# A change to a kernel

A Trainium2 kernel in raw Bass. Each change is traced through the code before it is run; then its result is given, and at the end why.

## The inputs

From the reference program:

~~~python
D_MODEL = 1024
BATCH = 1
SEQ = 256
DEPTH = 2
HEAD_DIM = 64
N_HEADS_A = 4
DIFF_DIM = HEAD_DIM // 2
N_HEADS_B = 4
N_HEADS_C = 4
N_HEADS_D = 4
BRANCH_WIDTH = 4 * HEAD_DIM
N_BRANCHES = 4
ROPE_THETA = 500000.0
ROPE_FRACTION = 4
Q_BLOCK = 128
DILATED_PATTERNS = ((128, 1), (512, 4), (2048, 16))
D_FF = 2048
CONV_WIDTH = 3
LN_EPS = 1e-5
DEEPNORM_ALPHA = (2.0 * DEPTH) ** 0.25
DEEPNORM_BETA = (8.0 * DEPTH) ** -0.25
kernel_name = 'hybrid_gated_parallel_mixers_deepnorm'
_drawn_inputs = setup_inputs
def setup_inputs(seed: int = 0) -> dict:
    key = jax.random.key(seed)
    ks = jax.random.split(key, 24)
    f32 = jnp.float32
    n = lambda k, shape: jax.random.normal(k, shape, dtype=f32)
    in_cols = 12 * BRANCH_WIDTH + N_HEADS_D + N_BRANCHES * D_MODEL
    x = n(ks[0], (BATCH, SEQ, D_MODEL))
    c = n(ks[1], (BATCH, D_MODEL))
    positions = (jnp.arange(SEQ, dtype=jnp.int32)[None, :]
                 + jax.random.randint(ks[2], (BATCH, 1), 0, 1024, dtype=jnp.int32))
    return {
        'x': x,
        'c': c,
        'positions': positions,
        'w_ada': n(ks[3], (DEPTH, D_MODEL, 6 * D_MODEL)) * D_MODEL ** -0.5,
        'b_ada': 0.02 * n(ks[4], (DEPTH, 6 * D_MODEL)),
        'w_in': n(ks[5], (DEPTH, D_MODEL, in_cols)) * D_MODEL ** -0.5,
        'lam_q1': 0.1 * n(ks[6], (DEPTH, DIFF_DIM)),
        'lam_k1': 0.1 * n(ks[7], (DEPTH, DIFF_DIM)),
        'lam_q2': 0.1 * n(ks[8], (DEPTH, DIFF_DIM)),
        'lam_k2': 0.1 * n(ks[9], (DEPTH, DIFF_DIM)),
        'subln_g': 1.0 + 0.02 * n(ks[10], (DEPTH, HEAD_DIM)),
        'forget_b': 4.0 + 0.5 * n(ks[11], (DEPTH, N_HEADS_D)),
        'w_branch': n(ks[12], (DEPTH, N_BRANCHES, BRANCH_WIDTH, D_MODEL)) * BRANCH_WIDTH ** -0.5,
        'w_o': n(ks[13], (DEPTH, D_MODEL, D_MODEL)) * D_MODEL ** -0.5 * DEEPNORM_BETA,
        'ln1_g': 1.0 + 0.02 * n(ks[14], (DEPTH, D_MODEL)),
        'ln1_b': 0.02 * n(ks[15], (DEPTH, D_MODEL)),
        'w_up': n(ks[16], (DEPTH, D_MODEL, 2 * D_FF)) * D_MODEL ** -0.5,
        'conv_w': n(ks[17], (DEPTH, CONV_WIDTH, 2 * D_FF)) * CONV_WIDTH ** -0.5,
        'conv_b': 0.02 * n(ks[18], (DEPTH, 2 * D_FF)),
        'w_down': n(ks[19], (DEPTH, D_FF, D_MODEL)) * D_FF ** -0.5 * DEEPNORM_BETA,
        'ln2_g': 1.0 + 0.02 * n(ks[20], (DEPTH, D_MODEL)),
        'ln2_b': 0.02 * n(ks[21], (DEPTH, D_MODEL)),
    }
def setup_inputs(seed=0):
    import zlib
    import numpy as np
    out = dict(_drawn_inputs(seed))
    spreads = {}
    factors = {'b_ada': 2.748,
     'lam_q1': 8.0,
     'lam_k1': 8.0,
     'lam_q2': 5.157,
     'lam_k2': 8.0,
     'subln_g': 22.23,
     'forget_b': 26.592,
     'conv_b': 7.64}
    for name, (base, spread) in spreads.items():
        noise = np.random.default_rng([zlib.crc32(name.encode()), seed]).standard_normal(out[name].shape)
        drawn = base * np.exp(spread * noise) if base else spread * noise
        out[name] = __import__('jax').numpy.asarray(drawn.astype(out[name].dtype))
    for name, factor in factors.items():
        out[name] = (out[name] * factor).astype(out[name].dtype)
    return out
~~~

## The kernel

This version passes the check below. Parts that the changes do not touch are left out, as marked.

~~~python
import math
from contextlib import ExitStack
import numpy as np
import concourse.bass as bass
from concourse import mybir
ALU = mybir.AluOpType
ACT = mybir.ActivationFunctionType
AX_X = mybir.AxisListType.X
F32 = mybir.dt.float32
F32R = mybir.dt.float32r
I32 = mybir.dt.int32
P = 128
D = 1024
SEQ = 256
DEPTH = 2
RB = SEQ // P
KT = D // P
DFF = 2048
FT = 2 * DFF // P
HD = 64
BW = 4 * HD
NBR = 4
EPS = 1e-5
ALPHA = (2.0 * DEPTH) ** 0.25
NEG = -1e30
GATE0 = 12 * BW + 4
CA, CC = 4, 8
THETA = 500000.0
RAW = 4
SPLIT = 3
# ... lines 31 to 39 stand in the diff
    if _w in ADA_STEPS:
        STREAM.append(("ada", ADA_STEPS.index(_w)))
NSTREAM = len(STREAM)
AT = {u: n for n, u in enumerate(STREAM)}
# ... lines 44 to 54 stand in the diff
    return u - 5 if 5 <= u < 21 else None
def small_bank_uses():
    uses = [("x", 0, j) for j in range(4)]
    for u in range(UNITS):
        i = score_head(u)
        if i is not None:
            uses += [("s", i, j) for j in range(2 if HEADS[i][0] == "A" else 1)]
        if u in QK_AFTER:
            uses += [("qk", QK_AFTER[u], j) for j in range(2)]
        if u in OT_AFTER:
            uses += [("o", OT_AFTER[u], 0)]
        if u in ADA_AFTER:
            uses += [("ada", ADA_AFTER[u], 0)]
        if u == U_UP - 1:
            uses += [("x", 1, j) for j in range(4)]
    return uses
SMALL = small_bank_uses()
NSMALL = len(SMALL)
S_AT = {k: n for n, k in enumerate(SMALL)}
PRE_SMALL = 6
assert NSMALL % 2 == 0
SCORES = [k for k in SMALL if k[0] == "s"]
K_AT = {k[1:]: n for n, k in enumerate(SCORES)}
NSC = len(SCORES)
PROBS = 5
def prob_slot(i, j):
    return i % 4 if j == 0 else 4
# ... lines 82 to 89 left out
C_LI = C_FREQ + CA + CC
NCONST = C_LI + 2 * DEPTH
def constants():
    t = np.zeros((P, NCONST), np.float32)
    t[:, C_IDN:C_IDN + P] = np.eye(P)
    q = np.arange(P)[:, None]
    for blk, base in ((0, 0), (1, P)):
        k = np.arange(P * (blk + 1))[None, :]
        dist = q + P * blk - k
        put = slice(base, base + P * (blk + 1))
        t[:, C_STRICT:C_STRICT + 3 * P][:, put] = np.where(dist > 0, 0.0, NEG)
        t[:, C_CAUSAL:C_CAUSAL + 3 * P][:, put] = np.where(dist >= 0, 0.0, NEG)
        count = sum(((dist >= 0) & (dist % dil == 0) & (dist <= window)).astype(int)
                    for window, dil in ((128, 1), (512, 4), (2048, 16)))
        t[:, C_DIL:C_DIL + 3 * P][:, put] = np.where(count > 0, np.log(np.maximum(count, 1)), NEG)
    for jt in range(RB):
        j = np.arange(P)[:, None] + P * jt
        t[:, C_NU + SEQ * jt:C_NU + SEQ * (jt + 1)] = np.where(j <= np.arange(SEQ)[None, :], -1.0, 0.0)
    t[:, C_FREQ:C_FREQ + CA] = np.float32(THETA) ** (-2.0 * np.arange(CA, dtype=np.float32) / (2 * CA))
    t[:, C_FREQ + CA:C_FREQ + CA + CC] = np.float32(THETA) ** (-2.0 * np.arange(CC, dtype=np.float32) / (2 * CC))
    for l in range(DEPTH):
        li = 0.8 - 0.6 * math.exp(-0.3 * l)
        t[:, C_LI + l] = li
        t[:, C_LI + DEPTH + l] = 1.0 - li
    return t
ENDS = {u: n for (u, t), n in MM_AT.items()}
PLAIN = [u for u in range(UNITS) if u not in ENDS]
NPLAIN = len(PLAIN)
def unit_end(u):
    if u < 0:
        return u == -1, 0
    return (True, ENDS[u] + 1) if u in ENDS else (False, PLAIN.index(u) + 1)
ONE = 1
class Own:
    def __init__(self, eng, sem, per_layer):
        self.eng, self.sem, self.per_layer = eng, sem, per_layer
        self.before, self.n, self.layer = 0, 0, 0
    def mark(self, ins):
        ins.then_inc(self.sem, 1)
        self.n += 1
        return self.n
    def after(self, n):
        self.eng.wait_ge(self.sem, self.layer * self.per_layer + (self.before + n))
    def link(self, ins):
        self.after(self.mark(ins))
    def enter(self, layer):
        self.before, self.n, self.layer = self.n, 0, layer
    def leave(self):
        assert self.n == self.per_layer, (self.sem, self.n)
ACT_OWN, DVE_OWN = 24, 216
def build(nc, x, c, positions, w_ada, b_ada, w_in, lam_q1, lam_k1, lam_q2, lam_k2, subln_g, forget_b, w_branch, w_o,
          ln1_g, ln1_b, w_up, conv_w, conv_b, w_down, ln2_g, ln2_b, table, out):
    with ExitStack() as ctx:
        def sb(name, shape, dt=F32):
            return ctx.enter_context(nc.sbuf_tensor(name, shape, dt))
        def sem(name):
            return ctx.enter_context(nc.semaphore(name))
        raw = sb("raw", [P, RAW, 2048])
        w_hi = sb("w_hi", [P, SPLIT, 2048], F32R)
        w_lo = sb("w_lo", [P, SPLIT, 2048], F32R)
        xr = sb("xr", [P, RB, D])
        h_hi = sb("h_hi", [P, KT, SEQ], F32R)
        h_lo = sb("h_lo", [P, KT, SEQ], F32R)
        br_hi = sb("br_hi", [P, KT, SEQ], F32R)
        br_lo = sb("br_lo", [P, KT, SEQ], F32R)
# ... lines 155 to 165 left out
        act_hi = sb("act_hi", [P, 16, SEQ], F32R)
        act_lo = sb("act_lo", [P, 16, SEQ], F32R)
        v_a = sb("v_a", [P, RB, BW])
        v_c = sb("v_c", [P, RB, BW])
        v_of = {"A": v_a, "B": v_b, "C": v_c, "D": v_d}
        with ExitStack() as phase:
            h_f32 = phase.enter_context(nc.sbuf_tensor("h_f32", [P, KT, SEQ], F32))
# ... lines 173 to 196 left out
        sc_col = sb("sc_col", [P, KT])
        sc_tmp = sb("sc_tmp", [P, 2, KT])
        b_col = sb("b_col", [P, 96])
        mod = sb("mod", [P, 4, KT])
        cv_rows = sb("cv_rows", [P, P])
        cv = sb("cv", [P, P])
        wf = sb("wf", [P, DEPTH * KT, 4])
        wf_hi = sb("wf_hi", [P, KT, 4], F32R)
        wf_lo = sb("wf_lo", [P, KT, 4], F32R)
        f_b = sb("f_b", [P, DEPTH, 4])
        f_v = sb("f_v", [P, RB, 4])
        f_l = sb("f_l", [P, RB, 4])
# ... lines 209 to 240 left out
        hi_ready, lo_ready = sem("hi_ready"), sem("lo_ready")
        unit_done = sem("unit_done")
# ... lines 243 to 250 left out
        h_hi_ready, h_lo_ready = sem("h_hi_ready"), sem("h_lo_ready")
        rope_ready = sem("rope_ready")
        f_ready, lf_ready, wf_ready = sem("f_ready"), sem("lf_ready"), sem("wf_ready")
# ... lines 254 to 260 left out
        m_hi_ready, m_lo_ready = sem("m_hi_ready"), sem("m_lo_ready")
        half_ready, acc_ready, mod_ready = sem("half_ready"), sem("acc_ready"), sem("mod_ready")
        cv_ready, base_ready, conv_ready = sem("cv_ready"), sem("base_ready"), sem("conv_ready")
        tanh_ready, prod_ready = sem("tanh_ready"), sem("prod_ready")
        act_hi_ready, act_lo_ready = sem("act_hi_ready"), sem("act_lo_ready")
# ... lines 266 to 273 left out
        ada_v, in_v, o_v, up_v, down_v = (ktiles(w) for w in (w_ada, w_in, w_o, w_up, w_down))
# ... lines 275 to 279 left out
        def _(sp):
# ... lines 281 to 289 left out
                    sp.wait_ge(acc_ready if w % 2 else half_ready, layer * 12 + (4 + w // 2 + 1))
            sp.dma_start(tab[:, :], table).then_inc(small_in, 16)
            sp.dma_start(c_rows[:, :], c.rearrange("b (k p) -> (b k) p", p=P)).then_inc(small_in, 16)
            sp.dma_start(b_rows[:, :], b_ada.rearrange("l (k p) -> (l k) p", p=P)).then_inc(small_in, 16)
            for a in range(PRE_ADA):
                if a >= RAW:
                    sp.wait_ge(acc_ready if a % 2 else half_ready, (a - RAW) // 2 + 1)
                sp.dma_start(wide(a % RAW), ada_v[:, 4 * (a % 2):4 * (a % 2) + 4,
                                                  512 * (a // 2):512 * (a // 2) + 512]).then_inc(raw_in[a % RAW], 16)
            with sp.Fori(0, DEPTH) as l:
                k_d = [sp.snap(l * KT + 4 * i) for i in range(2)]
                k_f = [sp.snap(l * 2 * KT + 4 * i) for i in range(4)]
                for n, (kind, w) in enumerate(STREAM):
                    slot = n % RAW
                    dst = wide(slot)
                    if kind == "ada":
                        chunk, half = w // 4, w % 4
                        col = (D * (chunk + 2) if chunk < 4 else D * (chunk - 4)) + 512 * (half // 2)
                        k0 = k_d[half % 2] if chunk < 4 else (DEPTH - 1) * KT + 4 * (half % 2)
                        src = ada_v[:, bass.ds(k0, 4), col:col + 512] if chunk < 4 else ada_v[:, k0:k0 + 4, col:col + 512]
                    elif w < U_GATE:
                        col = IN_BLOCKS[w // 2][0]
                        src = in_v[:, bass.ds(k_d[w % 2], 4), col:col + 512]
                    elif w < U_BR:
                        col = GATE0 + 512 * ((w - U_GATE) // 2)
                        src = in_v[:, bass.ds(k_d[w % 2], 4), col:col + 512]
                    elif w < U_O:
# ... lines 317 to 331 stand in the diff
            sp.wait_ge(x_done, ONE + 2 * DEPTH)
            sp.dma_start(out.rearrange("b (r p) d -> p (b r) d", p=P), xr[:, :, :]).then_inc(out_done, 16)
            sp.wait_ge(out_done, 16)
        @block.gpsimd
        def _(pool):
            pool.memset(nhalf[:, :], -0.5).then_inc(nhalf_ready, 1)
            pool.dma_start(xr[:, :, :], x.rearrange("b (r p) d -> p (b r) d", p=P)).then_inc(x_in, 16)
            pool.dma_start(pos_i[:, :], positions.rearrange("b (r p) -> p (b r)", p=P),
                           allow_slow_non_contiguous=True).then_inc(x_in, 16)
            for i, v in enumerate((lam_q1, lam_k1, lam_q2, lam_k2)):
                pool.dma_start(lam_in[:, i, :, :], v.partition_broadcast(P)).then_inc(x_in, 16)
            pool.dma_start(sub_g[:, :, :], subln_g.partition_broadcast(P)).then_inc(x_in, 16)
            pool.dma_start(f_b[:, :, :], forget_b.partition_broadcast(P)).then_inc(x_in, 16)
            pool.dma_start(wf[:, :, :], in_v[:, :, 12 * BW:12 * BW + 4]).then_inc(x_in, 16)
            pool.wait_ge(nhalf_ready, 1)
            def power(layer, k, n):
                pool.wait_ge(var_ready, layer * 3 + (k + 1))
                pool.tensor_tensor(rstd[:, 0:n], ve[:, 0:n], nhalf[:, 0:n], ALU.pow).then_inc(rstd_ready, 1)
            def row(t, layer, lo, n):
                return t[bass.ds(layer, 1), lo:lo + n].rearrange("l n -> (l n)").partition_broadcast(P)
            with pool.Fori(0, DEPTH) as l:
                pool.wait_ge(x_done, l * 2 + ONE)
                pool.dma_start(cv_rows[0:96, :], conv_w.rearrange("l t (k p) -> (l t k) p", p=P)[
                    bass.ds(l * 96, 96), :]).then_inc(cv_in, 16)
                pool.dma_start(cv_rows[96:128, :], conv_b.rearrange("l (k p) -> (l k) p", p=P)[
                    bass.ds(l * 32, 32), :]).then_inc(cv_in, 16)
# ... lines 358 to 368 left out
        def _(act):
            own = Own(act, act_own, ACT_OWN)
            act.sem_inc(pt_ready, ONE)
            act.wait_ge(s_full, 1)
            act.activation(sc_tmp[:, 0, :], small[0][:, 0:KT], ACT.Copy).then_inc(pre_act, 1)
            act.activation(sc_tmp[:, 1, :], small[0][:, 0:KT], ACT.Tanh, scale=0.5).then_inc(s_free[0], 1)
# ... lines 375 to 381 left out
            with act.Fori(0, DEPTH) as l:
# ... lines 383 to 390 left out
                def modulate(which):
                    act.wait_ge(mod_ready, l * 8 + (4 if which == 0 else 8))
                    for j in range(4):
# ... lines 394 to 405 left out
                        act.activation(h_hi[:, 2 * j:2 * j + 2, :], h_f32[:, 2 * j:2 * j + 2, :],
                                       ACT.Copy).then_inc(h_hi_ready, 1)
                def mm_wait(u, t=0):
                    n = MM_AT[(u, t)]
                    act.wait_ge(mm_full, l * NMM + (ONE + n + 1))
                    return mm[n % 2], mm_free[n % 2]
                def projections(b):
                    bank, free = mm_wait(2 * b + 1)
                    if b == 5:
                        act.wait_ge(s_full, l * NSMALL + (PRE_SMALL + S_AT[("qk", "A", 1)] + 1))
                    where = [(v_a, q_T[0]), (k_T[0], v_b), (v_c, q_T[1]), (k_T[1], v_d)]
                    for half in range(2):
                        src = bank[:, 2 * half:2 * half + 2, :]
                        if b < 4:
                            dst = where[b][half]
                            scale = 0.125 if dst in (q_T[0], q_T[1]) else 1.0
                            ins = act.activation(dst[:, :, :], src, ACT.Copy, scale=scale)
                        else:
                            ins = act.activation(qk_rows[:, :, half, :], src, ACT.Copy)
# ... lines 425 to 429 left out
                def softplus_log(src, dst):
                    own.link(act.activation(dst, src, ACT.Abs))
                    own.link(act.activation(dst, dst, ACT.Exp, scale=-1.0))
                    act.activation(dst, dst, ACT.Ln, bias=1.0).then_inc(log_ready, 1)
                def head_first(i):
                    b, h = HEADS[i]
                    if b == "B":
                        act.wait_ge(z_ready, l * 4 + (h + 1))
                        k = K_AT[(i, 0)]
                        softplus_log(probs[:, prob_slot(i, 0), :], soft[:, h % 2, :])
                        return
                    for j in range(2 if b == "A" else 1):
# ... lines 442 to 459 left out
                def qk_T(b):
                    s = 0 if b == "A" else 1
                    for j in range(2):
# ... lines 463 to 465 left out
                        act.activation(dst[:, :, :], small[k % 2][:, :].rearrange("p (t q) -> p t q", t=2), ACT.Copy,
                                       scale=0.125 if (b, j) == ("C", 0) else 1.0).then_inc(s_free[k % 2], 1)
# ... lines 468 to 470 left out
                    act.wait_ge(s_full, l * NSMALL + (PRE_SMALL + k + 1))
                    act.activation(br_hi[:, 2 * n:2 * n + 2, :], small[k % 2][:, :].rearrange("p (t q) -> p t q", t=2),
                                   ACT.Copy).then_inc(br_hi_ready, 1)
                def merged_hi(dt):
                    act.wait_ge(merged_ready, l * KT + (dt + 1))
                    act.activation(h_hi[:, dt, :], gated[:, dt % 2, 0, :], ACT.Copy, scale=0.5).then_inc(m_hi_ready, 1)
                def conv_base(m):
                    bank, _ = mm_wait(U_UP + 2 * m + 1)
                    if m >= 2:
                        act.wait_ge(act_lo_ready, l * 4 + m // 2)
                    y = (y_a, y_g)[m % 2]
                    for t in range(4):
                        f = 16 * (m % 2) + 4 * (m // 2) + t
                        act.activation(y[:, t, :], bank[:, t, :], ACT.Identity, bias=cv[:, 96 + f:97 + f],
                                       scale=cv[:, 64 + f:65 + f]).then_inc(base_ready, 1)
                def ffn_tanh(j):
                    act.wait_ge(conv_ready, l * 4 + (j + 1))
                    act.activation(th[:, :, :], y_a[:, :, :], ACT.Tanh, scale=0.5).then_inc(tanh_ready, 1)
                def ffn_hi(j):
                    act.wait_ge(prod_ready, l * 4 + (j + 1))
                    act.activation(act_hi[:, 4 * j:4 * j + 4, :], y_g[:, :, :], ACT.Copy).then_inc(act_hi_ready, 1)
                hi(0)
                hi(1)
                hi(2)
                modulate(0)
                hi(3)
# ... lines 497 to 511 stand in the diff
                        probs_T(s - 9)
                    if 0 <= s - 7 < 16:
                        head_second(s - 7)
                    if 0 <= s - 6 < 16:
                        head_first(s - 6)
                    if s - 1 in OT_AFTER:
                        branch_hi(OT_AFTER[s - 1])
                    if U_BR < s <= U_BR + 4:
                        merged_hi(2 * (s - U_BR - 1))
                        merged_hi(2 * (s - U_BR - 1) + 1)
                    if s == U_UP:
                        modulate(1)
# ... lines 524 to 533 stand in the diff
            own = Own(dve, dve_own, DVE_OWN)
            dve.sem_inc(lo_ready, ONE)
            own.link(dve.memset(ones[:, :], 1.0))
            def ada_unit(slot, half, buf):
                for k in range(4):
                    wk = wide(slot)[:, k, :]
                    sc = sc_col[:, 4 * half + k:4 * half + k + 1]
                    if half == 0 and k == 0:
                        ins = dve.tensor_scalar(acc[:, buf, :], wk, sc, None, ALU.mult)
                    else:
                        ins = dve.scalar_tensor_tensor(out=acc[:, buf, :], in0=wk, scalar=sc, in1=acc[:, buf, :],
                                                       op0=ALU.mult, op1=ALU.add)
                    if k < 3:
                        own.link(ins)
                    else:
                        ins.then_inc(acc_ready if half else half_ready, 1)
            def column(k, row, half, bias):
                src = small[k % 2][:, 0:4]
                dst = mod[:, row, 4 * half:4 * half + 4]
                if row % 2:
                    return dve.scalar_tensor_tensor(out=dst, in0=src, scalar=1.0, in1=bias, op0=ALU.add, op1=ALU.add)
                return dve.tensor_tensor(dst, src, bias, ALU.add)
            dve.wait_ge(pre_act, 1)
            dve.wait_ge(s_free[0], 2)
            own.link(dve.tensor_scalar(sc_tmp[:, 1, :], sc_tmp[:, 1, :], 0.5, 0.5, ALU.mult, ALU.add))
            own.link(dve.tensor_tensor(sc_col[:, :], sc_tmp[:, 0, :], sc_tmp[:, 1, :], ALU.mult))
            for a in range(PRE_ADA):
# ... lines 561 to 573 left out
            dve.sem_inc(pre_dve, 1)
# ... lines 575 to 605 left out
            dve.sem_inc(mod_ready, 4)
            dve.sem_inc(x_done, ONE)
            dve.wait_ge(pre_act, 4)
            with dve.Fori(0, DEPTH) as l:
# ... lines 610 to 628 left out
                def ada_out(blk):
# ... lines 630 to 637 left out
                    if chunk < 3:
                        dst_row = 2 + chunk - 1
                        bias = b_col[:, bass.ds(l * 48 + (8 * (chunk + 2) + 4 * half), 4)]
# ... lines 641 to 645 left out
                    dve.sem_inc(free, 1)
                    dve.sem_inc(mod_ready, 1)
                def h_lows():
                    def run(which):
                        for j in range(4):
                            dve.wait_ge(h_hi_ready, l * 8 + (4 * which + j + 1))
                            dve.tensor_tensor(h_lo[:, 2 * j:2 * j + 2, :], h_f32[:, 2 * j:2 * j + 2, :],
                                              h_hi[:, 2 * j:2 * j + 2, :].bitcast(F32), ALU.subtract)\
                                .then_inc(h_lo_ready, 1)
                    return run
                h_low = h_lows()
                def forget_logits():
                    dve.wait_ge(tr_full, l * NTR + 2)
                    dve.tensor_tensor(f_v[:, :, :], turn[:, 0:8].rearrange("p (r h) -> p r h", r=RB),
                                      fb_cur[:, :].unsqueeze(1).broadcast_to([P, RB, 4]), ALU.add).then_inc(f_ready, 1)
                    dve.wait_ge(f_ready, l + 1)
                    dve.sem_inc(tr_free, 1)
                def log_forget():
                    dve.wait_ge(log_ready, l * 5 + 1)
                    own.link(dve.scalar_tensor_tensor(out=f_lf[:, :, :], in0=f_v[:, :, :], scalar=0.0, in1=f_l[:, :, :],
# ... lines 666 to 671 left out
                def head_first(i):
                    b, h = HEADS[i]
                    for j in range(2 if b == "A" else 1):
# ... lines 675 to 678 left out
                        if b == "B":
                            own.link(dve.tensor_tensor(pr, bank[:, 0:384], tab[:, C_STRICT:C_STRICT + 384], ALU.add))
                            dve.sem_inc(z_ready, 1)
                            dve.sem_inc(free, 1)
                            continue
                        m0 = C_DIL if b == "C" else C_CAUSAL
                        scale = 32.0 ** -0.5 if b == "A" else 1.0
                        dve.sem_inc(seen_dve, 1)
# ... lines 687 to 693 left out
                        dve.sem_inc(free, 1)
                        dve.tensor_scalar(nmax[:, k, :], tmax[:, k, :], -1.0, None, ALU.mult).then_inc(sm_ready, 1)
                def exp_count(i):
                    return sum({"B": 1, "D": 2, "A": 4, "C": 2}[HEADS[n][0]] for n in range(i + 1))
                def head_second(i):
# ... lines 699 to 712 left out
                    if b != "A":
# ... lines 714 to 727 left out
                def rope(b):
                    n, r0, half = (16, 0, CA) if b == "A" else (8, CA, CC)
                    dve.wait_ge(mm_free[0 if b == "A" else 1], l * (NMM // 2) + (1 + 3))
# ... lines 731 to 741 left out
                def branch_rows(o):
# ... lines 743 to 746 left out
                    src = ov[:, :].rearrange("p (r h d) -> p r h d", r=RB, h=4)
                    if b in "CD":
                        ins = dve.tensor_tensor(o_rows[:, :, :, :], src,
                                                rden[:, o, :, :].unsqueeze(3).broadcast_to([P, RB, 4, HD]), ALU.mult)
                    else:
                        ins = dve.tensor_copy(o_rows[:, :, :, :], src)
                    own.link(ins)
                    dve.sem_inc(ov_free, 1)
                    if b == "A":
# ... lines 756 to 759 left out
                        dve.sem_inc(var_ready, 1)
# ... lines 761 to 769 left out
                    dve.sem_inc(o_ready, 1)
                def branch_lo(o):
# ... lines 772 to 777 left out
                    dve.sem_inc(free, 1)
                def merge(dt):
                    n = MM_AT[(U_BR + dt // 2, dt % 2)]
                    dve.wait_ge(mm_full, l * NMM + (ONE + n + 1))
                    g = gated[:, dt % 2, :, :]
                    if dt >= 2:
                        dve.wait_ge(m_lo_ready, l * KT + (dt - 1))
                    own.link(dve.scalar_tensor_tensor(out=g, in0=gates[:, :, dt, :], scalar=1.0, in1=mm[n % 2][:, :, :],
                                                      op0=ALU.add, op1=ALU.mult))
                    dve.sem_inc(mm_free[n % 2], 1)
                    own.link(dve.tensor_tensor(g[:, 0:2, :], g[:, 0:2, :], g[:, 2:4, :], ALU.add))
                    dve.tensor_tensor(g[:, 0, :], g[:, 0, :], g[:, 1, :], ALU.add).then_inc(merged_ready, 1)
                def merged_lo(dt):
                    dve.wait_ge(m_hi_ready, l * KT + (dt + 1))
                    dve.scalar_tensor_tensor(out=h_lo[:, dt, :], in0=gated[:, dt % 2, 0, :], scalar=0.5,
                                             in1=h_hi[:, dt, :].bitcast(F32), op0=ALU.mult, op1=ALU.subtract)\
                        .then_inc(m_lo_ready, 1)
                def residual(u, ob):
                    n = MM_AT[(u, 0)]
                    dve.wait_ge(mm_full, l * NMM + (ONE + n + 1))
                    bank = mm[n % 2][:, :, :].rearrange("p (r a) q -> p r (a q)", r=RB)
                    t = gated[:, 0, :, :].rearrange("p (r a) q -> p r (a q)", r=RB)
                    xs = xr[:, :, 512 * ob:512 * ob + 512]
                    dve.wait_ge(m_lo_ready, l * KT + KT)
                    own.link(dve.tensor_tensor(t, bank, g_row[:, 512 * ob:512 * ob + 512].unsqueeze(1)
                                               .broadcast_to([P, RB, 512]), ALU.mult))
                    dve.sem_inc(mm_free[n % 2], 1)
                    own.link(dve.scalar_tensor_tensor(out=xs, in0=xs, scalar=ALPHA, in1=t, op0=ALU.mult, op1=ALU.add))
                    for r in range(RB):
                        ins = dve.bn_stats(stats[:, r, ob, :], xs[:, r, :])
                    own.link(ins)
                def layer_norm(which):
                    dve.sem_inc(seen_dve, 1)
                    for r in range(RB):
                        ins = dve.bn_aggr(mv[:, r, :], stats[:, r, :, :].rearrange("p a b -> p (a b)"))
                    own.link(ins)
                    dve.tensor_scalar(ve[:, 0:2], mv[:, :, 1], EPS, None, ALU.add).then_inc(var_ready, 1)
                    dve.wait_ge(rstd_ready, l * 3 + (which + 2))
                    dve.wait_ge(ln_in, l * 64 + 32 * (which + 1))
                    for r in range(RB):
                        own.link(dve.tensor_scalar(xr[:, r, :], xr[:, r, :], mv[:, r, 0:1], rstd[:, r:r + 1],
                                                   ALU.subtract, ALU.mult))
                    for t, op in ((ln_g, ALU.mult), (ln_b, ALU.add)):
                        own.link(dve.tensor_tensor(xr[:, :, :], xr[:, :, :],
                                                   t[:, :].unsqueeze(1).broadcast_to([P, RB, D]), op))
                    dve.sem_inc(x_done, 1)
                def conv_taps(m):
                    n = MM_AT[(U_UP + 2 * m + 1, 0)]
                    bank, y = mm[n % 2], (y_a, y_g)[m % 2]
                    dve.wait_ge(base_ready, l * 32 + 4 * (m + 1))
                    for tap in (1, 0):
                        shift = 2 - tap
                        for t in range(4):
                            f = 16 * (m % 2) + 4 * (m // 2) + t
                            ins = dve.scalar_tensor_tensor(
                                out=y[:, t, shift:SEQ], in0=bank[:, t, 0:SEQ - shift],
                                scalar=cv[:, 32 * tap + f:32 * tap + f + 1], in1=y[:, t, shift:SEQ],
                                op0=ALU.mult, op1=ALU.add)
# ... lines 836 to 848 stand in the diff
                        .then_inc(act_lo_ready, 1)
                lo(0)
                lo(1)
                own.link(dve.tensor_copy(wf_hi[:, :, :], wf[:, bass.ds(l * KT, KT), :]))
                dve.tensor_tensor(wf_lo[:, :, :], wf[:, bass.ds(l * KT, KT), :], wf_hi[:, :, :].bitcast(F32),
                                  ALU.subtract).then_inc(wf_ready, 1)
                dve.tensor_copy(lam_cur[:, :], lam_n[:, bass.ds(l, 1)])
                dve.tensor_copy(sub_cur[:, :].unsqueeze(1), sub_g[:, bass.ds(l, 1), :])
                own.link(dve.tensor_copy(fb_cur[:, :].unsqueeze(1), f_b[:, bass.ds(l, 1), :]))
                h_low(0)
                lo(2)
# ... lines 860 to 872 stand in the diff
                    if 0 <= s - 6 < 16:
                        head_first(s - 6)
                    if s in (13, 17, 21, 25):
                        branch_rows((s - 13) // 4)
                    if s - 1 in OT_AFTER:
                        branch_lo(OT_AFTER[s - 1])
                    if s - 1 in ADA_AFTER:
                        ada_out(ADA_AFTER[s - 1])
                    if U_BR < s <= U_BR + 4:
                        dt = 2 * (s - U_BR - 1)
                        merge(dt)
# ... lines 884 to 891 stand in the diff
                        h_low(1)
# ... lines 893 to 901 stand in the diff
                own.leave()
        @block.tensor
        def _(pe):
            for s in (*mm_free, *s_free, ov_free, mm_full, unit_done):
                pe.sem_inc(s, 1)
            pe.wait_ge(small_in, 48)
            pe.wait_ge(s_free[0], 1)
            pe.transpose(small[0][:, 0:8], c_rows[:, :], idn[0:8, 0:8]).then_inc(s_full, 1)
            pe.wait_ge(s_free[1], 1)
            pe.transpose(small[1][:, 0:96], b_rows[:, :], idn[0:96, 0:96]).then_inc(s_full, 1)
            def ada_columns(bank, buf):
                for t in range(4):
                    ins = pe.matmul(bank[:, t:t + 1], acc[:, buf, P * t:P * t + P], ones[:, 0:1], start=True, stop=True)
                ins.then_inc(s_full, 1)
            for k in range(4):
                pe.wait_ge(acc_ready, k + 1)
                pe.wait_ge(s_free[k % 2], k // 2 + 2)
                ada_columns(small[k % 2], k % 2)
            pe.wait_ge(x_in, 16 * 9)
            with pe.Fori(0, DEPTH) as l:
                def s_take(key):
                    k = S_AT[key]
                    pe.wait_ge(s_free[k % 2], l * (NSMALL // 2) + (PRE_SMALL // 2 + k // 2 + 1))
                    return small[k % 2]
                def turn_x(which):
                    pe.wait_ge(x_done, l * 2 + (ONE + which))
# ... lines 928 to 948 left out
                def features_or_rows(w, group, form, src, kh):
# ... lines 950 to 952 left out
                    for half in range(2):
                        for t in range(2):
                            for kk in range(4):
                                k = 4 * kh + kk
                                c0 = 256 * half
                                if form[half] == "T":
                                    sl = slice(c0 + P * t, c0 + P * t + P)
                                    st = (hi[:, kk, sl], lo[:, kk, sl])
                                    mv_ = (src[0][:, k, :], src[1][:, k, :])
                                else:
                                    st = tuple(a[:, k, P * t:P * t + P] for a in src)
# ... lines 964 to 966 left out
                def rows(w, group, src, k0, first, last):
                    s = take_unit(w)
                    bank = mm_take(group) if first else mm[group % 2]
                    out = bank[:, :, :].rearrange("p (r a) q -> p r (a q)", r=RB)
                    hi, lo = (t[:, s, :].rearrange("p (k n) -> p k n", k=4) for t in (w_hi, w_lo))
                    for r in range(RB):
                        for kk in range(4):
                            k = k0 + kk
                            ins = passes(out[:, r, :], tuple(a[:, k, P * r:P * r + P] for a in src),
                                         (hi[:, kk, :], lo[:, kk, :]), first=first and kk == 0, last=last and kk == 3)
                    ins.then_inc(mm_full if last else unit_done, 1)
                def branches(w):
                    s = take_unit(w)
                    hi, lo = (t[:, s, :].rearrange("p (k n) -> p k n", k=8) for t in (w_hi, w_lo))
                    for t in range(2):
                        n = MM_AT[(w, t)]
# ... lines 983 to 990 left out
                def forget(src):
                    pe.wait_ge(wf_ready, l + 1)
                    pe.wait_ge(tr_free, l * 2 + 1)
                    for r in range(RB):
                        for k in range(KT):
                            ins = passes(turn[:, 4 * r:4 * r + 4], tuple(a[:, k, P * r:P * r + P] for a in src),
                                         (wf_hi[:, k, :], wf_lo[:, k, :]), first=(k == 0), last=(k == KT - 1))
                    ins.then_inc(tr_full, 1)
                def scores(i):
                    b, h = HEADS[i]
                    st = {"B": 0, "D": 1, "A": 0, "C": 1}[b]
# ... lines 1002 to 1009 left out
                    for j in range(2 if b == "A" else 1):
                        bank = s_take(("s", i, j))
                        dd = 32 if b == "A" else 64
                        hh = 2 * h + j if b == "A" else h
# ... lines 1014 to 1026 left out
                def turn_probs(i):
                    b, h = HEADS[i]
                    if b == "A":
                        pe.wait_ge(mix_ready, l * 4 + (h + 1))
                    else:
                        count = sum({"B": 1, "D": 2, "A": 4, "C": 2}[HEADS[n][0]] for n in range(i + 1))
# ... lines 1033 to 1041 left out
                def weigh(i):
# ... lines 1043 to 1053 left out
                    if h == 3:
                        pe.wait_ge(pv_done, l * 16 + (i + 1))
                        pe.sem_inc(ov_full, 1)
                def turn_qk(b):
                    pe.wait_ge(rope_ready, l * 2 + (1 if b == "A" else 2))
                    for j in range(2):
                        bank = s_take(("qk", b, j))
                        for ft in range(2):
                            for r in range(RB):
                                ins = pe.transpose(bank[:, SEQ * ft + P * r:SEQ * ft + P * r + P],
                                                   qk_rows[:, r, j, P * ft:P * ft + P], idn)
                        ins.then_inc(s_full, 1)
                def turn_o(o):
                    pe.wait_ge(o_ready, l * 4 + (o + 1))
                    bank = s_take(("o", o, 0))
                    flat = o_rows[:, :, :, :].rearrange("p r h d -> p r (h d)")
                    for c2 in range(2):
                        for r in range(RB):
                            ins = pe.transpose(bank[:, SEQ * c2 + P * r:SEQ * c2 + P * r + P],
                                               flat[:, r, P * c2:P * c2 + P], idn)
                    ins.then_inc(s_full, 1)
                def ada_sum(blk):
                    pe.wait_ge(acc_ready, l * 12 + (4 + blk + 1))
                    bank = s_take(("ada", blk, 0))
                    if blk // 2 in (0, 3):
                        pe.matmul(bank[:, :], ones[:, 0:P], acc[:, blk % 2, :], start=True, stop=True)\
                            .then_inc(s_full, 1)
                    else:
                        ada_columns(bank, blk % 2)
                h = (h_hi, h_lo)
                turn_x(0)
# ... lines 1085 to 1095 stand in the diff
                            pe.wait_ge(br_hi_ready, l * 4 + 4)
# ... lines 1097 to 1119 stand in the diff
                        scores(score_head(u))
                    if 0 <= u - 8 < 16:
                        turn_probs(u - 8)
                    if 0 <= u - 9 < 16:
                        weigh(u - 9)
                    if u in QK_AFTER:
                        turn_qk(QK_AFTER[u])
                    if u in OT_AFTER:
                        turn_o(OT_AFTER[u])
                    if u in ADA_AFTER:
                        ada_sum(ADA_AFTER[u])
_INS = ["x", "c", "positions", "w_ada", "b_ada", "w_in", "lam_q1", "lam_k1", "lam_q2", "lam_k2", "subln_g", "forget_b",
        "w_branch", "w_o", "ln1_g", "ln1_b", "w_up", "conv_w", "conv_b", "w_down", "ln2_g", "ln2_b"]
def kernel(**inputs):
    import numpy as _np
    import concourse.bacc as _bacc
    from concourse import mybir as _mybir
    from concourse.bass_utils import run_bass_kernel_spmd as _run
    nc = _bacc.Bacc("TRN2", target_bir_lowering=False, num_devices=1)
    arrays, args = {}, []
    for name in _INS:
        a = _np.ascontiguousarray(inputs[name])
        arrays[f"in_{name}_dram"] = a
        args.append(nc.dram_tensor(f"in_{name}_dram", a.shape, _mybir.dt.from_np(a.dtype), kind="ExternalInput").ap())
    t = constants()
    arrays["table_dram"] = t
    args.append(nc.dram_tensor("table_dram", t.shape, _mybir.dt.float32, kind="ExternalInput").ap())
# ... lines 1147 to 1149 left out
~~~

## The check

Each version is built for the chip and then run in the instruction-level simulator with its race detector on. The run must end, and the outputs must be finite and agree with the reference within bounds. A version can fail by a data race, a semaphore race, a deadlock, NaN or inf, wrong values, a read of memory that it has not written, or a refusal by the build. The simulator fills memory that was never written with NaN and refuses most reads of bytes that still belong to an earlier tile.

## Change 1, to the kernel above

~~~diff
--- before.py
+++ after.py
@@ -31,9 +31,11 @@
 UNITS = 60
 U_IN, U_GATE, U_BR, U_O, U_UP, U_DOWN = 0, 12, 28, 32, 36, 52
 IN_BLOCKS = [(2 * BW, "RT"), (4 * BW, "TR"), (8 * BW, "RT"), (10 * BW, "TR"), (0, "RR"), (6 * BW, "RR")]
+O_ORDER = [(0, 0), (1, 0), (0, 1), (1, 1)]
+DOWN_ORDER = [(0, 0), (0, 1), (0, 2), (1, 0), (1, 1), (1, 2), (0, 3), (1, 3)]
 ORDER = "BDAC"
 HEADS = [(b, h) for b in ORDER for h in range(4)]
-ADA_STEPS = [3, 4, 5, 16, 19, 21, 23, 25, 26, 27, 29, 30, 37, 39, 42, 44, 46, 48, 50, 51, 52, 53, 54, 55]
+ADA_STEPS = [2, 4, 6, 8, 10, 12, 19, 21, 23, 25, 27, 29, 37, 39, 41, 43, 45, 47, 49, 51, 52, 53, 54, 55]
 STREAM = []
 for _w in range(UNITS):
     STREAM.append(("w", _w))
@@ -44,11 +46,11 @@
 PRE_ADA = 8
 assert NSTREAM % RAW == 0 and PRE_ADA % RAW == 0 and UNITS % SPLIT == 0
 MM_GROUPS = [(u, 0) for u in range(1, 28, 2)] + [(28 + q, t) for q in range(4) for t in range(2)] \
-    + [(33, 0), (35, 0)] + [(u, 0) for u in range(37, 52, 2)] + [(55, 0), (59, 0)]
+    + [(34, 0), (35, 0)] + [(u, 0) for u in range(37, 52, 2)] + [(58, 0), (59, 0)]
 NMM = len(MM_GROUPS)
 MM_AT = {g: n for n, g in enumerate(MM_GROUPS)}
 assert NMM % 2 == 0
-QK_AFTER = {11: "A", 15: "C"}
+QK_AFTER = {11: "A", 16: "C"}
 OT_AFTER = {14: 0, 18: 1, 22: 2, 25: 3}
 ADA_AFTER = {ADA_STEPS[2 * i + 1] + 1: i for i in range(12)}
 def score_head(u):
@@ -317,15 +319,15 @@
                         dst = raw[:, slot, :].rearrange("p (k n) -> p k n", k=8)
                         src = br_v[:, bass.ds(k_d[0], 8), 256 * (w - U_BR):256 * (w - U_BR) + 256]
                     elif w < U_UP:
-                        col = 512 * ((w - U_O) // 2)
-                        src = o_v[:, bass.ds(k_d[w % 2], 4), col:col + 512]
+                        ob, kb = O_ORDER[w - U_O]
+                        src = o_v[:, bass.ds(k_d[kb], 4), 512 * ob:512 * ob + 512]
                     elif w < U_DOWN:
                         m = (w - U_UP) // 2
                         col = DFF * (m % 2) + 512 * (m // 2)
                         src = up_v[:, bass.ds(k_d[w % 2], 4), col:col + 512]
                     else:
-                        m = w - U_DOWN
-                        src = down_v[:, bass.ds(k_f[m % 4], 4), 512 * (m // 4):512 * (m // 4) + 512]
+                        ob, kb = DOWN_ORDER[w - U_DOWN]
+                        src = down_v[:, bass.ds(k_f[kb], 4), 512 * ob:512 * ob + 512]
                     slot_free(n, l)
                     sp.sem_inc(seen_sp, 1)
                     sp.dma_start(dst, src).then_inc(raw_in[slot], 16)
@@ -497,15 +499,18 @@
                 act.wait_ge(tr_full, l * NTR + 1)
                 act.activation(cv[:, :], turn[:, 0:P], ACT.Copy).then_inc(tr_free, 1)
                 for s in range(2, UNITS + 1):
+                    if U_UP + 3 <= s <= U_DOWN + 1 and s % 2:
+                        m = (s - U_UP - 3) // 2
+                        (ffn_hi if m % 2 else ffn_tanh)(m // 2)
                     if s + 2 < UNITS:
                         hi(s + 2)
-                    if s == 2:
-                        act.wait_ge(f_ready, l + 1)
-                        softplus_log(f_v[:, :, :], f_l[:, :, :])
                     if s - 1 in QK_AFTER:
                         qk_T(QK_AFTER[s - 1])
                     if s % 2 == 0 and s <= 12:
                         projections(s // 2 - 1)
+                    if s == 2:
+                        act.wait_ge(f_ready, l + 1)
+                        softplus_log(f_v[:, :, :], f_l[:, :, :])
                     if s % 2 == 0 and 14 <= s <= 28:
                         gate(s // 2 - 7)
                     if 0 <= s - 9 < 16:
@@ -524,10 +529,6 @@
                     if U_UP + 2 <= s <= U_DOWN and s % 2 == 0:
                         m = (s - U_UP) // 2 - 1
                         conv_base(m)
-                        if m % 2 == 0:
-                            ffn_tanh(m // 2)
-                        else:
-                            ffn_hi(m // 2)
                 own.leave()
         @block.vector
         def _(dve):
@@ -836,13 +837,13 @@
                         own.link(ins)
                     dve.sem_inc(mm_free[n % 2], 1)
                 def ffn_a(j):
-                    dve.sem_inc(conv_ready, 1)
                     dve.wait_ge(tanh_ready, l * 4 + (j + 1))
                     own.link(dve.scalar_tensor_tensor(out=y_a[:, :, :], in0=th[:, :, :], scalar=1.0, in1=y_a[:, :, :],
                                                       op0=ALU.add, op1=ALU.mult))
-                def ffn_g(j):
+                def ffn_product():
                     dve.scalar_tensor_tensor(out=y_g[:, :, :], in0=y_a[:, :, :], scalar=0.5, in1=y_g[:, :, :],
                                              op0=ALU.mult, op1=ALU.mult).then_inc(prod_ready, 1)
+                def ffn_lo(j):
                     dve.wait_ge(act_hi_ready, l * 4 + (j + 1))
                     dve.tensor_tensor(act_lo[:, 4 * j:4 * j + 4, :], y_g[:, :, :],
                                       act_hi[:, 4 * j:4 * j + 4, :].bitcast(F32), ALU.subtract)\
@@ -860,13 +861,16 @@
                 for s in range(2, UNITS + 1):
                     if s + 1 < UNITS:
                         lo(s + 1)
+                    if U_UP + 3 <= s <= U_DOWN + 1 and s % 2:
+                        m = (s - U_UP - 3) // 2
+                        (ffn_lo if m % 2 else ffn_a)(m // 2)
                     if s in ADA_STEPS:
                         ada(ADA_STEPS.index(s))
                     if s == 2:
                         forget_logits()
                     if s == 3:
                         log_forget()
-                    if s in (10, 13):
+                    if s in (10, 14):
                         rope("A" if s == 10 else "C")
                     if 0 <= s - 7 < 16:
                         head_second(s - 7)
@@ -884,8 +888,8 @@
                         merge(dt + 1)
                         merged_lo(dt)
                         merged_lo(dt + 1)
-                    if s == U_O + 2:
-                        residual(U_O + 1, 0)
+                    if s == U_O + 3:
+                        residual(U_O + 2, 0)
                     if s == U_O + 4:
                         residual(U_O + 3, 1)
                         layer_norm(0)
@@ -893,9 +897,12 @@
                     if U_UP + 2 <= s <= U_DOWN and s % 2 == 0:
                         m = (s - U_UP) // 2 - 1
                         conv_taps(m)
-                        (ffn_a if m % 2 == 0 else ffn_g)(m // 2)
-                    if s == U_DOWN + 4:
-                        residual(U_DOWN + 3, 0)
+                        if m % 2:
+                            ffn_product()
+                        else:
+                            dve.sem_inc(conv_ready, 1)
+                    if s == U_DOWN + 7:
+                        residual(U_DOWN + 6, 0)
                     if s == U_DOWN + 8:
                         residual(U_DOWN + 7, 1)
                         layer_norm(1)
@@ -1085,11 +1092,12 @@
                 pe.wait_ge(cv_in, l * 32 + 32)
                 pe.wait_ge(pt_ready, l * 16 + ONE)
                 pe.transpose(turn[:, 0:P], cv_rows[:, :], idn).then_inc(tr_full, 1)
-                pe.wait_ge(h_hi_ready, l * 8 + 4)
-                pe.wait_ge(h_lo_ready, l * 8 + 4)
                 for u in range(UNITS):
                     if u < U_BR:
                         form = IN_BLOCKS[u // 2][1] if u < U_GATE else "TT"
+                        if u < 2:
+                            pe.wait_ge(h_hi_ready, l * 8 + 2 * (u + 1))
+                            pe.wait_ge(h_lo_ready, l * 8 + 2 * (u + 1))
                         features_or_rows(u, MM_AT[(u | 1, 0)], form, h, u % 2)
                     elif u < U_O:
                         if u == U_BR:
@@ -1097,23 +1105,24 @@
                             pe.wait_ge(br_lo_ready, l * 4 + 4)
                         branches(u)
                     elif u < U_UP:
-                        if u < U_O + 2:
-                            pe.wait_ge(m_hi_ready, l * KT + 4 * (u - U_O + 1))
-                            pe.wait_ge(m_lo_ready, l * KT + 4 * (u - U_O + 1))
-                        rows(u, MM_AT[(u | 1, 0)], h, 4 * (u % 2), u % 2 == 0, u % 2 == 1)
+                        ob, kb = O_ORDER[u - U_O]
+                        if ob == 0:
+                            pe.wait_ge(m_hi_ready, l * KT + 4 * (kb + 1))
+                            pe.wait_ge(m_lo_ready, l * KT + 4 * (kb + 1))
+                        rows(u, MM_AT[(U_O + 2 + ob, 0)], h, 4 * kb, kb == 0, kb == 1)
                     elif u < U_DOWN:
                         if u == U_UP:
                             turn_x(1)
-                            pe.wait_ge(h_hi_ready, l * 8 + 8)
-                            pe.wait_ge(h_lo_ready, l * 8 + 8)
+                        if u < U_UP + 2:
+                            pe.wait_ge(h_hi_ready, l * 8 + 4 + 2 * (u - U_UP + 1))
+                            pe.wait_ge(h_lo_ready, l * 8 + 4 + 2 * (u - U_UP + 1))
                         features_or_rows(u, MM_AT[(u | 1, 0)], "TT", h, u % 2)
                     else:
-                        m = u - U_DOWN
-                        if m < 4:
-                            pe.wait_ge(act_hi_ready, l * 4 + (m + 1))
-                            pe.wait_ge(act_lo_ready, l * 4 + (m + 1))
-                        rows(u, MM_AT[(U_DOWN + 4 * (m // 4) + 3, 0)], (act_hi, act_lo), 4 * (m % 4), m % 4 == 0,
-                             m % 4 == 3)
+                        ob, kb = DOWN_ORDER[u - U_DOWN]
+                        if ob == 0:
+                            pe.wait_ge(act_hi_ready, l * 4 + (kb + 1))
+                            pe.wait_ge(act_lo_ready, l * 4 + (kb + 1))
+                        rows(u, MM_AT[(U_DOWN + 6 + ob, 0)], (act_hi, act_lo), 4 * kb, kb == 0, kb == 3)
                     if u == 1:
                         forget(h)
                     if score_head(u) is not None:
~~~

### Trace

1. The diff, hunk by hunk.
 - Tables: adds `O_ORDER` and `DOWN_ORDER`, moves `ADA_STEPS`.
 - `MM_GROUPS` ends move to (34,0) and (58,0); qk "C" moves from unit 15 to 16.
 - SP: `src` of units 32–35 and 52–59 is indexed by `ob, kb`.
 - ACT: `ffn_tanh`/`ffn_hi` move to the top of the next odd step; `softplus_log` goes after `projections(0)`.
 - DVE: `ffn_g` splits into `ffn_product` and `ffn_lo`; `ffn_a`/`ffn_lo` run at odd steps; rope "C" moves 13→14; residuals move to s=35 and s=59.
 - PE: h waits are split over two units; O and down rows follow the new orders.

2. O banks. The group list has 14+8=22 entries before (34,0), so n=22 (mm bank pair 0) and n=23 (pair 1). Unit 32 is (0,0) and opens 22; 33 is (1,0) and opens 23; 34 is (0,1) and closes 22; 35 is (1,1) and closes 23. Do the two open groups clear each other's bits? `mm[n % 2]` differs. Within one, the view `p r (a q)` gives each `r` 512 fp32, one 2 KiB bank. The Trainium skill says a `first_mm` clears only its own bank in the quadrants written, so the groups stay apart.

3. Down banks. n=32 and 33. Units 52,53,54,58 carry kb 0,1,2,3 of ob 0; 55,56,57,59 those of ob 1. `first` is kb 0 (52, 55) and `last` is kb 3 (58, 59). Unit 55 takes pair 1 after n=31, freed by `conv_taps(7)` at s=52. `mm_full` increments come as 32 then 33, in the order of n. `ENDS` and `PLAIN` are derived from the groups, with as many ends as before; 55 is plain and its rows call increments `unit_done`, while 34 and 58 increment `mm_full`. `residual(34,0)`, `(35,1)`, `(58,0)`, `(59,1)` use keys that exist.

4. Operand readiness. Unit 0 reads k 0..3, which is h pieces j=0,1; the wait is l*8+2. Unit 1 waits l*8+4. Units 36 and 37 wait l*8+6 and l*8+8. For O, unit 32 waits 4 merged tiles and unit 34 waits 8; unit 33 reads the first four, already awaited. For down, waits fall at 52, 53, 54 and 58 for quarters 1..4; the ob 1 units read quarters already awaited by the same PE stream. Could a later consumer have leaned on the old full wait before unit 0? Every output of these groups follows unit 1 or unit 37, where the full count stands.

5. Small banks. The list is rebuilt by `small_bank_uses` in the order scores, qk, o, ada, which is PE's own order. ada_sum falls after units 5, 9, 13, 22, 26, 30, 40, 44, 48, 52, 54, 56. Running the list: x 0–3, s0=4, ada0=5, ..., ada1=10, qkA=13,14, s7=15, s8=16,17, ada2=18, s9=19,20, o0=21, s10=22,23, s11=24,25, qkC=26,27, s12=28; x1=38–41, ada11=47. NSMALL is 48, even.

6. Does unit 13 block? ada2 (18) needs use 16 freed by DVE `head_first(8)` at s=14. Before that DVE runs `lo(15)`, rope C and `head_second(7)`. Rope C needs `projections(5)`, ACT s=12. ACT's s=14 needs unit 13's matmuls and `turn_probs(5)`, both before `ada_sum` on PE. So DVE arrives, and frees 16 and 17; 18 follows at s=14. Use 20 needs 18, and 21 needs 19, freed at s=15. No cycle.

7. qk C at unit 16. Use 26 needs 24, freed by DVE `head_first(11)` at s=17; 27 needs 25. ACT at s=17 waits on 26 before its own `head_first(11)`. Ahead of its frees DVE needs ACT's exponentials of head 10 from s=16, not from s=17. `rope_ready` came at s=14. PE's `scores(12)` at unit 17 then needs ACT's `qk_T`, which needs only unit 16 work and `hi(19)`, whose slot unit 16 frees. The wait inside scores is in lines left out; the order of dependence is acyclic.

8. Raw ring. Stream: w0 w1 w2 a0 w3 w4 a1 w5 w6 a2 w7. w5 is n=7, in slot 3 after a0. ACT needs w5 at s=3; DVE consumes a0 at s=2, after only `lo(3)`, which needs `hi(3)` from before the loop. With spacing two, w(p+3) waits on ada(p): ACT s=p+1 against DVE s=p. At the dense end w57 waits on ada 54 (DVE s=54), wanted at ACT s=55; w59 on ada 55. Closed. `assert NSTREAM % RAW` holds with 84.

9. acc buffers and modulation. Block b writes `acc[b%2]` after `ada_out(b-2)`: b=2 starts at s=10 against s=6; b=6 at 37 against 27; b=8 at 45 against 41; b=11 at 54 against 53. Gate chunk 0 lands by s=10, chunk 3 at s=41 and 45, after the residual at s=36 and before s=59. Shift and scale blocks 2–5 land at 14, 23, 27, 31, before `modulate(1)`. Does writing mod rows 2–3 at s=14 of layer 1 overrun ACT's reading in layer 0? DVE awaited `h_hi_ready` in `h_low(1)` there, which follows those reads.

10. FFN. s=38: `conv_base(0)`, `conv_taps(0)`, `conv_ready`. s=39: `ffn_tanh(0)`, `ffn_a(0)`. s=40: m=1, then `ffn_product`, after `ffn_a`'s link and the taps' link. s=41: `ffn_hi(0)` after `prod_ready`, `ffn_lo(0)` after `act_hi_ready`. s=42: `conv_base(2)` overwrites y_a; its wait on `act_lo_ready` l*4+1 comes after every reader. m=3 is the same for y_g. `th` is rewritten at s=43 after `conv_ready` 2, which follows `ffn_a(0)`'s link. Last: s=52 m=7, s=53 `ffn_hi(3)` and `ffn_lo(3)`, before unit 58 needs quarter 3. Every (m, step) pair occurs once.

11. Remaining places. `softplus_log` still precedes the B heads, so `log_ready` l*5+1 is the forget one; `projections(0)` needs only unit 1. DVE's `log_forget` at s=3 waits it out. Link counts per layer do not change, so 24 and 216 hold. Residual at s=35 waits for all of `m_lo_ready` before reusing `gated`. SP reads k_d[kb], kb≤1, and k_f[kb], kb≤3, within bounds.

12. Forecast: no fault is found. The riskiest new access is `conv_base(m+1)` overwriting y_a or y_g now that the FFN tail is deferred; `act.wait_ge(act_lo_ready, l * 4 + m // 2)` closes it. Some residual doubt lies in lines left out, such as when the gate bias row is loaded.

Verdict before the run: it passes the check (chance of passing: 86 in 100).

### Result

The version failed with a data race.

~~~text
RaceCondition: Single-core race (core 0)
WRITE(w_hi) without proper synchronization with prior op READ(w_hi) which is PE instruction #2874, but this WRITE is only synchronized with PE instructions through #2859.
Prior Instruction I-7260 :  PE Matmult out=[dt.float32@mm0_set+512:[[1024, 128], [1, 512]]] in=[dt.float32r@w_hi_set+2048:[[6144, 128], [1, 512]], dt.float32r@act_lo_set+3200:[[4096, 128], [1, 128]]] start_tensor_calc=False stop_tensor_calc=False tile_size=(128, 128) tile_position=(0, 0) 
Current Instruction I-896 : ACT Activation wait:S[unit_done]>=R[Activation_tmp_890] out=[dt.float32r@w_hi_set+2048:[[6144, 128], [1, 2048]]] in=[dt.float32@raw_set+2048:[[8192, 128], [1, 2048]], 0, 1, 0] func=ActivationFunctionType.Copy  update:S[hi_ready]++1
~~~

## Trying a fix

The message names a PE matmul that reads `w_hi` at offset 2048, slot 1 of 3, with `act_lo` at 3200. That is row 12 of 256 plus 128, so quarter 3; the output is `mm0`, ob 0. Together they name unit 58. The unordered writer is the ACT copy from raw slot 1 into `w_hi` slot 1: `hi(1)` of the next layer, which must wait for unit 1 - 3 = -2, the previous layer's 58.

`unit_end(-2)` still returns `(u == -1, 0)`, a plain end on `unit_done`. The new `MM_GROUPS` entry (58, 0) makes 58 increment `mm_full`, so `unit_done` stops at unit 57. Step 3 checked only the derived tables.

The repair must make -2 wait on `mm_full`. In `unit_end`, count 0 already denotes all groups of earlier layers, including 58 and 59. Unit -3 stays plain, because 57 is plain.

~~~diff
--- before.py
+++ after.py
@@ -120,5 +120,5 @@
 def unit_end(u):
     if u < 0:
-        return u == -1, 0
+        return u >= -2, 0
     return (True, ENDS[u] + 1) if u in ENDS else (False, PLAIN.index(u) + 1)
 ONE = 1
~~~

`hi(1)` now uses the wait that `hi(2)` already uses, so PE's reads in units 58 and 59 precede the overwrite. In the first layer that wait equals the initial increment. Later, unit 59 needs only work that ACT and DVE finished before the new layer, so no cycle forms. No count or space changes. Waiting for 59 as well is one unit more than needed. The remaining risk is a second fault in the next layer, or another use of `unit_end` in left-out lines. Chance of passing: 87 in 100.

The patched version passed the check.

The run bears out that the wait for carried-over unit -2 on `unit_done` was the fault, and that a wait on `mm_full` closes it; it was made in the simulator, not on a chip. The patch cures the race but adds more order than needed. Count 0 covers unit 59 too, so `hi(1)` gives up its overlap with unit 59. That `hi` calls `unit_end` with unit - 3 rests on left-out lines. The bound -2 is still a literal that a later regrouping could break.

## Why change 1 failed

The rule, from the code: the wait before a slot's overwrite must cover an increment that is ordered after the last read, such as one by the last reader or by a PE matmul issued after it. `return u == -1, 0` met it before the change, when units 57 and 58 were both plain and `unit_done` counted them. A chip is exposed too: the Trainium skill, in "Trainium Architecture — The Big Picture", says engines run in parallel and synchronise only through semaphores.

The trace in hindsight. Step 3 stopped short. It noted rightly that "`ENDS` and `PLAIN` are derived from the groups, with as many ends as before" and that "34 and 58 increment `mm_full`", then closed. `unit_end`, printed whole, is not derived for u < 0: its literal case assumes that unit 59 alone among the last three ends a group.

Step 8 walked the raw ring across units but never the `SPLIT` ring of `w_hi` and `w_lo` over the layer edge. Taking unit 1 of layer 1 by hand, with 58 as its previous reader, shows the mismatch of semaphores before the run.

Step 12's riskiest access was thus the wrong one; the y_a and y_g reuse is ordered by the printed `act_lo_ready` wait. The patched version passed with the bank, small-use, raw-ring and FFN orders of steps 2, 5, 8 and 10 unchanged.

To carry over. When a change moves which units of a ring signal which semaphore, recheck the helper that picks the wait for every slot carried across the loop's back edge, especially a literal case such as `u == -1` that encodes the old last units.
